# A change to a kernel

A Trainium2 kernel in Tile. Each change is traced through the code before it is run; then its result is given, and at the end why.

## The inputs

From the reference program:

~~~python
D_MODEL = 1024
BATCH = 1
SEQ = 512
DEPTH = 1
EPS = 1e-6
A_HEAD_DIM = 64
A_HEADS_PER_GROUP = 4
A_GROUPS = ((128, 1), (512, 4), (2048, 16))
A_HEADS = A_HEADS_PER_GROUP * len(A_GROUPS)
A_WIDTH = A_HEADS * A_HEAD_DIM
A_OUT = A_HEADS_PER_GROUP * A_HEAD_DIM
A_ROT_DIM = A_HEAD_DIM // 4
A_ROPE_THETA = 500000.0
B_HEADS = 8
B_NOPE = 64
B_ROPE = 32
B_QK = B_NOPE + B_ROPE
B_V = 64
B_Q_RANK = 512
B_KV_RANK = 256
B_ROPE_THETA = 10000.0
B_BLOCK = 128
B_OUT = B_HEADS * B_V
D_FF = 4 * D_MODEL
IN_A = 3 * A_WIDTH
IN_B = B_Q_RANK + B_KV_RANK + B_ROPE
IN_G = 2 * D_MODEL
IN_TOTAL = IN_A + IN_B + IN_G
CHUNK = 64
Q_BLOCK = 128
NEG_BIG = -1e30
EXP_CLIP = 60.0
D_MIX = D_MODEL
N_MIXERS = 4
GROUP_W = D_MIX // N_MIXERS
S5_CH = 16
S5_GROUPS = GROUP_W // S5_CH
S5_STATE = 64
S5_DT_MIN = 1e-3
S5_DT_MAX = 1e-1
HG_HEADS = 4
HG_DH = GROUP_W // HG_HEADS
FOX_HEADS = 4
FOX_DH = GROUP_W // FOX_HEADS
ML_HEADS = 4
ML_DH = GROUP_W // ML_HEADS
ML_CONV = 4
F32 = jnp.float32
def setup_inputs(seed=0):
    out = dict(first_inputs(seed))
    for name, value in second_inputs(seed + 1).items():
        if name != "x":
            out[name + "_2"] = value
    return out
def setup_inputs(seed=0):
    import zlib
    import numpy as np
    out = dict(_drawn_inputs(seed))
    spreads = {}
    factors = {'b_gate': 7.981,
     's5_lambda_re_2': 64.0,
     's5_c_re_2': 2.726,
     'mix_gain_2': 5.301,
     'ln_mix_pre_2': 3.481,
     'ln_mix_post_2': 4.694,
     'ln_ffn_pre_2': 4.369,
     'ln_ffn_post_2': 22.994,
     's5_b_re_2': 2.791,
     's5_b_im_2': 2.947,
     's5_c_im_2': 5.696}
    for name, (base, spread) in spreads.items():
        noise = np.random.default_rng([zlib.crc32(name.encode()), seed]).standard_normal(out[name].shape)
        drawn = base * np.exp(spread * noise) if base else spread * noise
        out[name] = jnp.asarray(drawn.astype(out[name].dtype))
    for name, factor in factors.items():
        out[name] = (out[name] * factor).astype(out[name].dtype)
    return out
~~~

## The kernel

This version passes the check below. Parts that the changes do not touch are left out, as marked.

~~~python
import math
from contextlib import ExitStack, contextmanager
import numpy as np
import concourse.bass as bass
import concourse.tile as tile
from concourse import mybir
from concourse._compat import with_exitstack
F32 = mybir.dt.float32
F32R = mybir.dt.float32r
BF16 = mybir.dt.bfloat16
U32 = mybir.dt.uint32
I32 = mybir.dt.int32
AF = mybir.ActivationFunctionType
OP = mybir.AluOpType
AX = mybir.AxisListType
D = 1024
T = 512
KD = D // 128
EPS = 1e-6
# ... lines 20 to 25 stand in the diff
    def rows(k0, n):
        return [128 * (k0 + i) for i in range(n)]
    for g in range(3):
        for nm in ("q", "k", "v"):
# ... lines 30 to 37 stand in the diff
        for h in range(2):
            u["uq", hh, h] = ("mla_w_uq", rows(2 * h, 2), list(range(384 * hh, 384 * hh + 384)))
    for hh in range(2):
        u["ukv", hh] = ("mla_w_ukv", rows(0, 2), list(range(512 * hh, 512 * hh + 512)))
    for m in range(16):
        u["G", m] = ("w_in", rows(0, 8), list(range(3104 + 128 * m, 3232 + 128 * m)))
# ... lines 44 to 51 left out
    for m in range(8):
        for k in range(4):
            u["ff2", m, k] = ("w_ff2", rows(8 * k, 8), list(range(128 * m, 128 * m + 128)))
    for nm, c0 in (("s5u", 0), ("hq", 256), ("hf", 512), ("fq", 1280), ("fk", 1536), ("mq", 2052), ("mk", 2308)):
        for m in range(2):
            u[nm, m] = ("w_in_2", rows(0, 8), list(range(c0 + 128 * m, c0 + 128 * m + 128)))
    for nm, c0 in (("hi", 768), ("hg", 1024), ("fv", 1792), ("mv", 2564), ("mo", 2820)):
# ... lines 59 to 75 stand in the diff
_o = 0
for _k, (_w, _r, _c) in UNITS.items():
# ... lines 78 to 94 left out
def _rope(tok, theta, rot):
    half = rot // 2
# ... lines 97 to 101 left out
def _consts():
# ... lines 103 to 110 left out
    kk = np.arange(256)[None, :]
# ... lines 112 to 114 left out
    ms = [np.where(o, 0.0, NEG) for o in ok]
# ... lines 116 to 142 left out
def pack(inp):
# ... lines 144 to 146 left out
    for k, (w, r, c) in UNITS.items():
# ... lines 148 to 150 left out
        c0 = c[0]
# ... lines 152 to 181 left out
def program(ctx: ExitStack, tc: tile.TileContext, A, out, dbg=None, blocks=(1, 2)):
    nc = tc.nc
    PE, ACT, DVE, POOL = nc.tensor, nc.scalar, nc.vector, nc.gpsimd
# ... lines 185 to 190 stand in the diff
        pass
    @contextmanager
    def phase(name, **bufs):
        with ExitStack() as st:
            CTX.bufs = bufs
            for a, n in (("cp", "c"), ("sp", "s"), ("up", "u")):
# ... lines 197 to 202 stand in the diff
    def mps():
        return psum.tile([128, 512], F32, name="mps", tag="mps", bufs=4)
    def small(n, nm="s", bufs=8, p=128):
        return CTX.sp.tile([p, n], F32, name=nm, tag=f"s{nm}", bufs=bufs)
    pv = cp.tile([128, NPV], F32, name="pv")
# ... lines 208 to 218 left out
    identb = cp.tile([128, 128], BF16, name="identb")
    POOL.tensor_copy(identb, ident)
    eps = cp.tile([128, 1], F32, name="eps")
    POOL.memset(eps, EPS)
# ... lines 223 to 239 stand in the diff
        return v(hi), v(lo)
    def mm3(ps, w, x, first, last):
        PE.matmul(ps, lhsT=w[0], rhs=x[0], start=first, stop=False)
        PE.matmul(ps, lhsT=w[0], rhs=x[1], start=False, stop=False)
        PE.matmul(ps, lhsT=w[1], rhs=x[0], start=False, stop=last)
    def split(src, scale=None, tag="u", nm="sp"):
        hi, lo = u(nm + "h", F32R, tag=tag), u(nm + "l", F32R, tag=tag)
        if scale is None:
            ACT.copy(hi, src)
            DVE.tensor_tensor(lo, src, hi.bitcast(F32), op=OP.subtract)
        else:
# ... lines 251 to 290 stand in the diff
        w = small(32, "rsq", 6)
        xh, t = w[0:m, 0:c], w[0:m, 16:16 + c]
        DVE.tensor_scalar(xh, src, 1.0 / n, EPS, op0=OP.mult, op1=OP.add)
        DVE.tensor_scalar(t.bitcast(I32), xh.bitcast(I32), 1, None, op0=OP.logical_shift_right)
        DVE.tensor_scalar(dst.bitcast(I32), t.bitcast(I32), -1.0, 1597463007.0, op0=OP.mult, op1=OP.add)
        DVE.tensor_scalar(xh, xh, -0.5, None, op0=OP.mult)
        for _ in range(3):
            DVE.tensor_tensor(t, dst, dst, op=OP.mult)
            DVE.tensor_tensor(t, t, xh, op=OP.mult)
            DVE.scalar_tensor_tensor(dst, t, 1.5, dst, op0=OP.add, op1=OP.mult)
    def spread(r, n=4):
        ps = mps()
        for i in range(n):
            PE.matmul(ps[:, 128 * i:128 * i + 128], lhsT=r[:, i:i + 1].to_broadcast([128, 128]), rhs=ident,
                      start=True, stop=True)
        return ps
# ... lines 307 to 319 stand in the diff
        t = small(256, "rope", 3)[0:m]
        t1 = t[:, 0:h * rot].rearrange("p (h r) -> p h r", h=h)
        t2 = t[:, h * rot:2 * h * rot].rearrange("p (h r) -> p h r", h=h)
        b = lambda a: a[:, None, :].to_broadcast([m, h, a.shape[1]])
        eng.tensor_tensor(t1, X, b(tab[:, 0:rot]), op=OP.mult)
        eng.tensor_tensor(t2[:, :, 0:half], X[:, :, half:rot], b(tab[:, rot:rot + half]), op=OP.mult)
        eng.tensor_tensor(t2[:, :, half:rot], X[:, :, 0:half], b(tab[:, rot + half:2 * rot]), op=OP.mult)
        eng.tensor_tensor(X, t1, t2, op=OP.add)
    def tokpick(g, j):
        if g == 0:
            return lambda a: a[:, 128 * j:128 * j + 128]
        return lambda a: a[:, j:T:4]
    def mix1(H):
        xs = []
        ssx = SumSq()
# ... lines 335 to 337 left out
        def shpick(b):
            lo, hi = max(128 * b - 64, 0), min(128 * b + 64, T)
            return lambda a: a[:, lo:hi]
        picks = [tokpick(g, j) for g in range(2) for j in range(4)] + [shpick(b) for b in range(5)]
# ... lines 342 to 344 left out
        rsq(r_tm[0:64, 8:13:4], rps[0:64, 8:13:4], D)
        rsq(r_tm[:, 9:12], rps[:, 9:12], D)
        RX = u("RX")
        ACT.copy(RX, spread(r_tm))
        OG = {}
# ... lines 350 to 363 stand in the diff
                rc = 8 + j if g == 0 else 4 + j
                ACT.activation(v[0:m], ps[0:m, 0:256], AF.Copy, scale=r_tm[0:m, rc:rc + 1])
                if g == 0:
                    kp = small(32, "kp", 2)
                    ACT.activation(kp[0:m], ps[0:m, 256:288], AF.Copy, scale=r_tm[0:m, rc:rc + 1])
                    o = COFF["ropeS"][0]
                    rope(kp[0:m, None, :], cst[0:m, o + 64 * j:o + 64 * j + 64], 32, POOL)
                    tp = mps()
                    PE.transpose(tp[0:32, 0:m], kp[0:m], ident[0:m, 0:m])
                    t0 = max(128 * j - 64, 0)
                    ACT.copy(kpeT[:, t0:t0 + m], tp[0:32, 0:m])
# ... lines 375 to 381 stand in the diff
                tpv = tp.rearrange("p (a j t) -> p a j t", a=2, j=2)
# ... lines 383 to 389 stand in the diff
                    ACT.activation(t, ps[:, 0:256], AF.Copy, scale=r_tm[:, 4 * (g > 0) + j:4 * (g > 0) + j + 1])
                    o = COFF["ropeA"][0] + 32 * (4 * (g > 0) + j)
                    rope(t.rearrange("p (h d) -> p h d", h=4)[:, :, 0:16], cst[:, o:o + 32], 16, POOL)
                    for a in range(2):
                        PE.transpose(tpv[:, a, jj, :], t[:, 128 * a:128 * a + 128], ident)
                for a in range(2):
                    dst = res[a][:, 256 * jp:256 * jp + 256]
                    (ACT.copy if a == 0 else DVE.tensor_copy)(dst, tpv[:, a].rearrange("p j t -> p (j t)"))
            return res
        def attn_a(g, QT, KT, V):
            st = small(32, "st", 3)
            stv = st.rearrange("p (j e) -> p j e", j=4)
            OG[g] = [u("og"), u("og")]
            def blocks(j):
                if g:
                    return [(128 * j, 128, V[j])]
                lo, hi = max(128 * j - 64, 0), min(128 * j + 192, T)
                mid = 128 * j + 64
                return [(lo, mid - lo, V[j]), (mid, hi - mid, V[j + 1])]
            step = 1 if g == 0 else 2
            for j0 in range(0, 4, step):
                js = range(j0, j0 + step)
                nb = len(blocks(j0))
                W = sum(x[1] for x in blocks(j0))
                mo = 256 * min(j0, 2) if g == 0 else 768 + 128 * (g - 1)
                po = mps()
                pov = po[:, 0:256 * step].rearrange("p (a j t) -> p a j t", a=2, j=step)
                for e in range(2):
                    rr = slice(64 * e, 64 * e + 64)
                    S = mps()
                    P = u("P")
                    tp = mps()
                    PT = u("PT")
                    Sv, Pv = (x.rearrange("p (j a k) -> p j a k", j=step, a=2)[:, :, :, 0:W] for x in (S, P))
                    tpv, PTv = (x.rearrange("p (j a b q) -> p j a b q", j=step, a=2, b=nb) for x in (tp, PT))
                    for jj, j in enumerate(js):
                        k0 = blocks(j)[0][0]
# ... lines 427 to 464 left out
        def combine_a():
# ... lines 466 to 487 left out
            OA = []
            for a in range(2):
                o = None
                for g in range(3):
# ... lines 492 to 497 left out
                                      rhs=ident, start=True, stop=True)
                    DVE.tensor_tensor(OG[g][a], ps, OG[g][a], op=OP.mult)
                    if g:
                        POOL.tensor_tensor(OG[0][a], OG[0][a], OG[g][a], op=OP.add)
                dump(f"oa{a}", OG[0][a])
                OA.append(split(OG[0][a], nm="oa"))
            return OA
        V0 = proj_v(0)
        Q0 = proj_qk(0, "q")
        K0 = proj_qk(0, "k")
# ... lines 508 to 515 stand in the diff
        zps = mps()
        for c in range(2):
            for j in range(4):
                PE.matmul(zps[:, 4 * c + j:4 * c + j + 1], lhsT=ssz[c].t[:, 128 * j:128 * j + 128],
                          rhs=ones[:, 0:1], start=True, stop=True)
        rho = CTX.cp.tile([128, 8], F32, name="rho")
        r2 = small(4, "r2", 1)
        DVE.tensor_tensor(r2, r_tm[:, 0:4], r_tm[:, 0:4], op=OP.mult)
        for c in range(2):
            DVE.tensor_tensor(rho[:, 4 * c:4 * c + 4], zps[:, 4 * c:4 * c + 4], r2, op=OP.mult)
            rsq(rho[:, 4 * c:4 * c + 4], rho[:, 4 * c:4 * c + 4], (512, 256)[c])
            DVE.tensor_tensor(rho[:, 4 * c:4 * c + 4], rho[:, 4 * c:4 * c + 4], r_tm[:, 0:4], op=OP.mult)
        for g in (1, 2):
            V = proj_v(g)
            Q = proj_qk(g, "q")
            K = proj_qk(g, "k")
            attn_a(g, Q, K, V)
        OA = combine_a()
# ... lines 534 to 547 stand in the diff
                tv = t.rearrange("p (h d) -> p h d", h=4)
                rope(tv[:, :, 64:96], cst[:, o:o + 64], 32, DVE)
                tp = mps()
                for h in range(4):
                    PE.transpose(tp[0:96, 128 * h:128 * h + 128], tv[:, h, :], ident)
# ... lines 553 to 565 stand in the diff
                v = v2[:, 256 * (j % 2):256 * (j % 2) + 256].rearrange("p (h d) -> p h d", h=4)
                pv_ = ps.rearrange("p (h d) -> p h d", h=4)
                ACT.activation(t, pv_[:, :, 0:64], AF.Copy, scale=rho[:, 4 + j:5 + j])
                DVE.tensor_scalar(v, pv_[:, :, 64:128], rho[:, 4 + j:5 + j], None, op0=OP.mult)
                Vb.append(v)
                tp = mps()
                for h in range(4):
                    PE.transpose(tp[0:64, 128 * h:128 * h + 128], t[:, h, :], ident)
                for h in range(4):
                    (ACT.copy if h % 2 else DVE.tensor_copy)(kT[h][0:64, 128 * j:128 * j + 128],
                                                             tp[0:64, 128 * h:128 * h + 128])
            for a in range(2):
                rl = small(8, "rl", 2)
                po = mps()
                for i in range(4):
                    for e in range(2):
                        h = 2 * a + e
                        S = mps()
                        PE.matmul(S, lhsT=qT[h][0:96, 128 * i:128 * i + 128], rhs=kT[h][0:96, :],
                                  start=True, stop=True)
                        mx = small(1, "mxb", 6)
                        DVE.tensor_reduce(mx, S, axis=AX.X, op=OP.max)
                        DVE.tensor_scalar(mx, mx, -sB, None, op0=OP.mult)
                        P = u("P")
                        ACT.activation(P, S, AF.Exp, scale=sB, bias=mx, accum_out=rl[:, 2 * i + e:2 * i + e + 1])
                        tp = mps()
# ... lines 592 to 598 left out
                DVE.reciprocal(rl, rl)
                lb = mps()
                for i in range(4):
                    for e in range(2):
                        PE.matmul(lb[64 * e:64 * e + 64, 128 * i:128 * i + 128],
                                  lhsT=rl[:, 2 * i + e:2 * i + e + 1].to_broadcast([128, 64]),
                                  rhs=ident, start=True, stop=True)
                ob = u("ob")
                ACT.copy(ob, lb)
                DVE.tensor_tensor(ob, po, ob, op=OP.mult)
                dump(f"ob{2 * hh + a}", ob)
                OB.append(split(ob, nm="ob"))
        hb = CTX.cp.tile([128, 16], F32, name="hb")
# ... lines 612 to 619 stand in the diff
            gates.append(gt)
# ... lines 621 to 685 stand in the diff
        nc.scalar.dma_start(out=p2[:, 0:ow], in_=A["p2"][:, 0:ow])
        nc.scalar.dma_start(out=wglu, in_=A["p2"][:, ow:ow + 512])
# ... lines 688 to 696 left out
        nc.scalar.dma_start(out=hm, in_=A["hm"])
# ... lines 698 to 723 stand in the diff
            return ts, [ts[j // 2][:, 256 * (j % 2):256 * (j % 2) + 256] for j in range(4)]
        SOt, SO = two("so")
        G = CTX.cp.tile([128, 4, 12], F32, name="G")
        for j, ps in tm("mo", 268):
            ACT.activation(SO[j], ps[:, 0:256], AF.Tanh, scale=rh[:, j:j + 1])
# ... lines 729 to 733 left out
        ACT.activation(LS, LS, AF.Exp, scale=-1.0)
        ACT.activation(LS, LS, AF.Ln, bias=1.0)
        DVE.scalar_tensor_tensor(LS2, G, 0.0, LS, op0=OP.min, op1=OP.subtract)
# ... lines 737 to 763 left out
        ACT.activation(EM, EM, AF.Exp, scale=-1.0)
# ... lines 765 to 793 left out
        _, HV = two("hv")
        for j, ps in tm("hi"):
# ... lines 796 to 801 left out
        for j, ps in tm("hg"):
# ... lines 803 to 891 left out
        def headnorm(O, mul, extra, gi, nm):
# ... lines 893 to 907 left out
            res = []
# ... lines 909 to 920 left out
        for j in range(4):
            po = mps()
            for h in range(4):
# ... lines 924 to 933 left out
                if j >= 2:
                    for s in range(2):
                        full.append((S256[e, s][:, 256 * m + 128 * (j - 2):256 * m + 128 * (j - 2) + 128], s))
                for i, (l, vj) in enumerate(full):
                    PE.matmul(o, lhsT=l, rhs=HV[vj][:, hd], start=False, stop=(i == len(full) - 1))
            ACT.copy(HOj[j], po[:, 0:256])
# ... lines 940 to 946 stand in the diff
            o, _ = P2OFF["conv"]
            cw = lambda i: p2[:, o + 4 * (2 * half + m) + i:o + 4 * (2 * half + m) + i + 1]
            y, th = u("cy"), u("cth")
            ACT.activation(y, zp[:, 0:512], AF.Copy, scale=cw(0))
# ... lines 951 to 958 left out
        for j, ps in tm("mv"):
            POOL.memset(MV[j][:, :, 64:65], 1.0)
            ACT.activation(MV[j][:, :, 0:64], ps[:, 0:256].rearrange("p (h d) -> p h d", h=4), AF.Copy,
                           scale=rt[:, j:j + 1])
# ... lines 963 to 985 left out
        for j in range(4):
            po = mps()
# ... lines 988 to 999 left out
        half = CTX.cp.tile([128, 1], F32, name="half")
# ... lines 1001 to 1004 left out
        for nm, lst, r1, r2, sg in (("fq", fq, 64, 96, 1.0), ("fk", fk, 96, 64, -1.0)):
# ... lines 1006 to 1019 left out
        for j, ps in tm("fv"):
            ACT.activation(FV[j], ps[:, 0:256], AF.Copy, scale=rt[:, j:j + 1])
        FO, FOj = two("fo")
        for i in range(4):
            n = 128 * i + 128
            po = mps()
            fl = small(4, "fl", 3)
            for h in range(4):
                S = mps()
                PE.matmul(S[:, 0:n], lhsT=fq[h][0:97, 128 * i:n], rhs=fk[h][0:97, 0:n], start=True, stop=False)
                PE.matmul(S[:, 128 * i:n], lhsT=identb, rhs=maskb[:, 1024:1152], start=False, stop=True)
                mx = small(1, "mxf", 6)
# ... lines 1032 to 1047 left out
        def cmul(re, im, ar, ai, br, bi, t, eng=POOL):
# ... lines 1049 to 1054 left out
        sc = CTX.cp.tile([128, 32, 8], F32, name="s5s")
# ... lines 1056 to 1061 left out
        DVE.tensor_tensor(mag, lr, dt, op=OP.mult)
        rho4, uph = nx(), (nx(), nx())
        ACT.activation(rho4, mag, AF.Exp, scale=4.0)
        ACT.activation(mag, mag, AF.Exp)
        DVE.tensor_tensor(ang, li, dt, op=OP.mult)
# ... lines 1067 to 1090 left out
        DVE.tensor_tensor(den, lr, lr, op=OP.mult)
        DVE.tensor_tensor(w0, li, li, op=OP.mult)
        DVE.tensor_tensor(den, den, w0, op=OP.add)
        DVE.reciprocal(den, den)
        DVE.tensor_scalar(am1, pw[1][0], -1.0, None, op0=OP.add)
        DVE.tensor_tensor(w0, am1, lr, op=OP.mult)
        DVE.tensor_tensor(w1, pw[1][1], li, op=OP.mult)
        DVE.tensor_tensor(w0, w0, w1, op=OP.add)
        DVE.tensor_tensor(cf[0], w0, den, op=OP.mult)
        DVE.tensor_tensor(w0, pw[1][1], lr, op=OP.mult)
        DVE.tensor_tensor(w1, am1, li, op=OP.mult)
        DVE.tensor_tensor(w0, w0, w1, op=OP.subtract)
        DVE.tensor_tensor(cf[1], w0, den, op=OP.mult)
# ... lines 1104 to 1107 left out
        bb = u("s5b")
# ... lines 1109 to 1115 left out
        def pad(dst, i, src, neg=False):
# ... lines 1117 to 1149 left out
        for hb in range(2):
# ... lines 1151 to 1164 left out
            od, _ = P2OFF["d"]
# ... lines 1166 to 1173 left out
        CT = [[u("ct") for _ in range(2)] for _ in range(2)]
# ... lines 1175 to 1183 left out
        ts = [u("s5u"), u("s5u")]
        for s_ in range(7):
            n = 1 << s_
            for hb in range(2):
                f = lambda t: t.rearrange("p (b c) -> p b c", b=4)
                src = [f(CT[c][hb])[:, :, 0:n] for c in range(2)]
                dst = [f(CT[c][hb])[:, :, n:2 * n] for c in range(2)]
                pb = [cur[c][:, 4 * hb:4 * hb + 4, None].to_broadcast([128, 4, n]) for c in range(2)]
# ... lines 1192 to 1205 left out
        for hb in range(2):
# ... lines 1207 to 1213 left out
            C, S = CT[0][hb], CT[1][hb]
# ... lines 1215 to 1245 left out
        for m in range(2):
            ps = mps()
            for k in range(2):
                PE.matmul(ps, lhsT=wg[:, k, 128 * m:128 * m + 128], rhs=gf[k], start=(k == 0), stop=(k == 1))
            y = u("ya")
            ACT.activation(y, ps, AF.Tanh, scale=0.5)
# ... lines 1252 to 1258 stand in the diff
        DVE.tensor_scalar(hg_, pvc("mix_gain_2", 0, 2), 0.5, None, op0=OP.mult)
        YA = []
        for m in range(2):
            DVE.tensor_tensor(ya[m], ya[m], RA, op=OP.mult)
            YA.append(split(ya[m], hg_[:, m:m + 1], nm="ya"))
            if dbg is not None:
                dt_ = u("dump")
# ... lines 1266 to 1331 stand in the diff
def kernel(**inputs):
# ... lines 1333 to 1344 left out
~~~

## The check

Each version is built for the chip and then run in the instruction-level simulator with its race detector on. The run must end, and the outputs must be finite and agree with the reference within bounds. A version can fail by a data race, a semaphore race, a deadlock, NaN or inf, wrong values, a read of memory that it has not written, or a refusal by the build. The simulator fills memory that was never written with NaN and refuses most reads of bytes that still belong to an earlier tile. Tile gives a tile its slot at its first write; tiles of one tag take their slots in the order in which the code first writes them, while other ready work may be reordered; a deadlock over slots is found when the kernel is built.

## Change 1, to the kernel above

~~~diff
--- before.py
+++ after.py
@@ -20,6 +20,8 @@
 NEG = -1e30
 D_FF = 4096
 D_FF2 = 2816
+TMK = {256: ((0, 4), (4, 4)), 268: ((0, 3), (3, 3), (6, 2)), 288: ((0, 3), (3, 3), (6, 2)),
+       384: ((0, 2), (2, 2)), 512: ((0, 2),)}
 def _units():
     u = {}
     qkv = {"q": 0, "k": 768, "v": 1536}
@@ -30,8 +32,8 @@
             c = list(range(qkv[nm] + 256 * g, qkv[nm] + 256 * g + 256))
             if nm == "v" and g == 0:
                 c += list(range(3072, 3104))
-            for h in range(2):
-                u[f"A{nm}{g}", h] = ("w_in", rows(4 * h, 4), c)
+            for h, (k0, n) in enumerate(TMK[len(c)]):
+                u[f"A{nm}{g}", h] = ("w_in", rows(k0, n), c)
     for m in range(6):
         u["Bz", m] = ("w_in", rows(0, 8), list(range(2304 + 128 * m, 2432 + 128 * m)))
     for hh in range(2):
@@ -59,17 +61,16 @@
         c = list(range(c0, c0 + 256))
         if nm == "mo":
             c += list(range(2048, 2052)) + list(range(3076, 3084))
-        for h in range(2):
-            u[nm, h] = ("w_in_2", rows(4 * h, 4), c)
+        for h, (k0, n) in enumerate(TMK[len(c)]):
+            u[nm, h] = ("w_in_2", rows(k0, n), c)
     for m in range(8):
         u["out2", m] = ("w_out_2", rows(0, 8), list(range(128 * m, 128 * m + 128)))
     for m in range(22):
         u["gate", m] = ("w_ffn_gate_2", rows(0, 8), list(range(128 * m, 128 * m + 128)))
         u["up", m] = ("w_ffn_up_2", rows(0, 8), list(range(128 * m, 128 * m + 128)))
     for m in range(8):
-        for h in range(2):
-            u["down", m, h, 0] = ("w_ffn_down_2", rows(11 * h, 6), list(range(128 * m, 128 * m + 128)))
-            u["down", m, h, 1] = ("w_ffn_down_2", rows(11 * h + 6, 5), list(range(128 * m, 128 * m + 128)))
+        for h, n in enumerate((8, 8, 6)):
+            u["down", m, h] = ("w_ffn_down_2", rows(8 * h, n), list(range(128 * m, 128 * m + 128)))
     return u
 UNITS = _units()
 UOFF = {}
@@ -185,6 +186,7 @@
     cp = ctx.enter_context(tc.tile_pool(name="cst", bufs=1))
     wpool = ctx.enter_context(tc.tile_pool(name="w", bufs=1))
     hpool = ctx.enter_context(tc.tile_pool(name="h", bufs=1))
+    xpool = ctx.enter_context(tc.tile_pool(name="xs", bufs=1))
     psum = ctx.enter_context(tc.tile_pool(name="ps", bufs=1, space=bass.MemoryType.PSUM))
     dram = ctx.enter_context(tc.tile_pool(name="scr", bufs=1, space=bass.MemoryType.DRAM))
     class CTX:
@@ -197,6 +199,8 @@
                 setattr(CTX, a, st.enter_context(tc.tile_pool(name=f"{n}_{name}", bufs=1, reuse_waits="tile")))
             yield
     def u(nm="u", dt=F32, tag="u"):
+        if tag == "xs":
+            return xpool.tile([128, 512], dt, name=nm, tag=tag, bufs=16)
         return CTX.up.tile([128, 512], dt, name=nm, tag=tag, bufs=CTX.bufs[tag])
     def acc():
         return psum.tile([128, 512], F32, name="acc", tag="acc", bufs=4)
@@ -223,17 +227,17 @@
     def pvc(k, i=0, n=1):
         o, _ = PV[k]
         return pv[:, o + i:o + i + n]
-    alt = [0]
+    WB = (3, 5)
     def wunit(*key):
         if len(key) == 1:
             key = key[0]
         w, r, c = UNITS[key]
         nk, n = len(r), len(c)
-        raw = wpool.tile([128, 1152], F32, name="wraw", tag="wraw", bufs=3)[:, 0:nk * n]
+        raw = wpool.tile([128, 1024], F32, name="wraw", tag="wraw", bufs=WB[0])[:, 0:nk * n]
         o = UOFF[key]
         nc.sync.dma_start(out=raw, in_=A["wp"][o:o + 128 * nk * n].rearrange("(p n) -> p n", p=128))
-        hi = wpool.tile([128, 1152], F32R, name="whi", tag="whi", bufs=4)[:, 0:nk * n]
-        lo = wpool.tile([128, 1152], F32R, name="wlo", tag="wlo", bufs=4)[:, 0:nk * n]
+        hi = wpool.tile([128, 1024], F32R, name="whi", tag="whi", bufs=WB[1])[:, 0:nk * n]
+        lo = wpool.tile([128, 1024], F32R, name="wlo", tag="wlo", bufs=WB[1])[:, 0:nk * n]
         ACT.copy(hi, raw)
         DVE.tensor_tensor(lo, raw, hi.bitcast(F32), op=OP.subtract)
         v = lambda t: t.rearrange("p (k n) -> p k n", k=nk)
@@ -251,40 +255,86 @@
             ACT.activation(hi, src, AF.Copy, scale=scale)
             DVE.scalar_tensor_tensor(lo, src, scale, hi.bitcast(F32), op0=OP.mult, op1=OP.subtract)
         return hi, lo
-    def lin_fm(xs, units, col, sel=lambda k: (0, k)):
-        ps = acc()
+    ALL = slice(0, T)
+    HALF = (slice(0, 256), slice(256, 512))
+    def wtile(keys, col=0):
+        parts = []
+        for key in keys:
+            hi, lo = wunit(key)
+            parts += [(hi[:, k, col:col + 128], lo[:, k, col:col + 128]) for k in range(hi.shape[1])]
+        return parts
+    def lin(ps, w, xs, ts=ALL):
         n = len(xs)
         for k in range(n):
-            ui, kk = sel(k)
-            wh, wl = units[ui]
-            mm3(ps, (wh[:, kk, col:col + 128], wl[:, kk, col:col + 128]), xs[k], k == 0, k == n - 1)
+            mm3(ps, w[k], (xs[k][0][:, ts], xs[k][1][:, ts]), k == 0, k == n - 1)
+    def lin_fm(xs, keys, col=0):
+        ps = acc()
+        lin(ps, wtile(keys, col), xs)
         return ps
-    def lin_tm(ps, xs, pick, units, per, c0, n):
+    def layer(ms, keys, xs, sink, first=0, last=0, done=None):
+        n = len(xs)
+        head, body, tail = ms[:first], ms[first:len(ms) - last], ms[len(ms) - last:]
+        ws = {m: wtile(keys(m)) for m in head}
+        for ts in HALF if head else ():
+            pss = {m: acc()[:, 0:256] for m in head}
+            for k in range(n):
+                for m in head:
+                    mm3(pss[m], ws[m][k], (xs[k][0][:, ts], xs[k][1][:, ts]), k == 0, k == n - 1)
+            for m in head:
+                sink(m, pss[m], ts)
+        for m in body:
+            ps = acc()
+            lin(ps, wtile(keys(m)), xs)
+            sink(m, ps, ALL)
+        ws = {m: wtile(keys(m)) for m in tail}
+        for ts in HALF if tail else ():
+            for m in tail:
+                ps = acc()[:, 0:256]
+                lin(ps, ws[m], xs, ts)
+                sink(m, ps, ts)
+            done(ts)
+    def lin_tm(ps, xs, pick, w, c0, n):
         K = len(xs)
         for k in range(K):
-            wh, wl = units[k // per]
-            kk = k % per
+            wh, wl = w[k]
             xh, xl = pick(xs[k][0]), pick(xs[k][1])
-            mm3(ps, (xh, xl), (wh[:, kk, c0:c0 + n], wl[:, kk, c0:c0 + n]), k == 0, k == K - 1)
+            mm3(ps, (xh, xl), (wh[:, c0:c0 + n], wl[:, c0:c0 + n]), k == 0, k == K - 1)
+    def wrows(nm, n):
+        parts = []
+        for h in range(len(TMK[n])):
+            hi, lo = wunit(nm, h)
+            parts += [(hi[:, k], lo[:, k]) for k in range(hi.shape[1])]
+        return parts
     class SumSq:
         def __init__(self):
-            self.t = None
-        def add(self, src, eng=None):
+            self.t, self.seen, self.extra = None, set(), []
+        def add(self, src, ts=ALL, eng=None, keep=False):
+            if self.t is None:
+                self.t = u("ss")
+            n = (ts.start, ts.stop)
+            if n == (0, T) and not self.seen:
+                self.seen = {(0, T), (0, 256), (256, 512)}
+                ACT.activation(self.t, src, AF.Square)
+                return
+            if n not in self.seen:
+                self.seen.add(n)
+                ACT.activation(self.t[:, ts], src, AF.Square)
+                return
             s = u("sq")
-            ACT.activation(s, src, AF.Square)
-            if self.t is None:
-                self.t = s
+            ACT.activation(s[:, ts], src, AF.Square)
+            if keep:
+                self.extra.append(s)
             else:
-                (eng or DVE).tensor_tensor(self.t, self.t, s, op=OP.add)
-        def sums(self, picks=None, extra=()):
+                (eng or DVE).tensor_tensor(self.t[:, ts], self.t[:, ts], s[:, ts], op=OP.add)
+        def sums(self, picks=None, ts=ALL):
             ps = mps()
-            ts = [self.t] + list(extra)
-            picks = picks or [lambda a, j=j: a[:, 128 * j:128 * j + 128] for j in range(4)]
+            src = [self.t] + self.extra
+            picks = picks or [lambda a, t=t: a[:, t:t + 128] for t in range(ts.start, ts.stop, 128)]
             for i, p in enumerate(picks):
-                for n, t in enumerate(ts):
+                for n, t in enumerate(src):
                     a = p(t)
                     PE.matmul(ps[0:a.shape[1], i:i + 1], lhsT=a, rhs=ones[:, 0:1], start=(n == 0),
-                              stop=(n == len(ts) - 1))
+                              stop=(n == len(src) - 1))
             return ps[:, 0:len(picks)]
     def rsq(dst, src, n):
         m, c = dst.shape
@@ -307,13 +357,48 @@
     def dump(name, ap, dst=None):
         if dbg is not None and name in dbg:
             nc.gpsimd.dma_start(out=dbg[name] if dst is None else dst(dbg[name]), in_=ap)
-    def post(ys, ss, H, gk):
-        r = small(4, "rpost", 2)
-        rsq(r, ss.sums(), D)
-        R = spread(r)
-        for m in range(8):
-            DVE.tensor_tensor(ys[m], ys[m], R, op=OP.mult)
-            DVE.scalar_tensor_tensor(H[m], ys[m], pvc(gk, m), H[m], op0=OP.mult, op1=OP.add)
+    class Post:
+        def __init__(self, H, gk, pre=None):
+            self.H, self.gk, self.pre, self.ss = H, gk, pre, SumSq()
+            self.ys = [u("y") for _ in range(8)]
+        def sink(self, m, ps, ts, part=None):
+            y = self.ys[m][:, ts]
+            if part is None:
+                ACT.copy(y, ps)
+                self.ss.add(ps, ts, POOL if m < 6 else DVE)
+            else:
+                DVE.tensor_tensor(y, ps, part, op=OP.add)
+                self.ss.add(y, ts, POOL if m < 6 else DVE)
+        def done(self, ts):
+            j0, n = ts.start // 128, (ts.stop - ts.start) // 128
+            r = small(4, "rpost", 4)[:, 0:n]
+            sums = self.ss.sums(ts=ts)
+            if self.pre is None:
+                rsq(r, sums, D)
+            else:
+                p = self.pre[:, j0:j0 + n]
+                q = small(4, "rpost2", 4)[:, 0:n]
+                DVE.tensor_tensor(q, p, p, op=OP.mult)
+                DVE.tensor_tensor(q, q, sums, op=OP.mult)
+                rsq(r, q, D)
+                DVE.tensor_tensor(r, r, p, op=OP.mult)
+            R = spread(r, n)[:, 0:128 * n]
+            for m in range(8):
+                y, h = self.ys[m][:, ts], self.H[m][:, ts]
+                DVE.tensor_tensor(y, y, R, op=OP.mult)
+                DVE.scalar_tensor_tensor(h, y, pvc(self.gk, m), h, op0=OP.mult, op1=OP.add)
+    def prenorm(H, gk, want):
+        xs = [(u("xh", F32R, tag="xs"), u("xl", F32R, tag="xs")) for _ in range(KD)]
+        ss = SumSq()
+        for ts in HALF:
+            for k in range(KD):
+                h, g = H[k][:, ts], pvc(gk, k)
+                hi, lo = xs[k][0][:, ts], xs[k][1][:, ts]
+                ACT.activation(hi, h, AF.Copy, scale=g)
+                DVE.scalar_tensor_tensor(lo, h, g, hi.bitcast(F32), op0=OP.mult, op1=OP.subtract)
+                ss.add(h, ts, POOL)
+            want(ts, ss.sums(ts=ts))
+        return xs
     def rope(X, tab, rot, eng):
         m, h = X.shape[0:2]
         half = rot // 2
@@ -350,14 +435,14 @@
         scr = dram.tile([3, T, 8], F32, name="scr")
         kpeT = u("kpeT")[0:32]
         def proj_v(g):
-            us = [wunit(f"Av{g}", h) for h in range(2)]
+            us = wrows(f"Av{g}", 288 if g == 0 else 256)
             nt = 5 if g == 0 else 4
             n = 288 if g == 0 else 256
             V = []
             for j in range(nt):
                 ps = acc()
                 m = 64 if g == 0 and j in (0, 4) else 128
-                lin_tm(ps[0:m, 0:n], xs, shpick(j) if g == 0 else tokpick(g, j), us, 4, 0, n)
+                lin_tm(ps[0:m, 0:n], xs, shpick(j) if g == 0 else tokpick(g, j), us, 0, n)
                 if j % 2 == 0:
                     vt = u("va")
                 v = vt[:, 256 * (j % 2):256 * (j % 2) + 256]
@@ -375,7 +460,7 @@
                 V.append(v)
             return V
         def proj_qk(g, nm):
-            us = [wunit(f"A{nm}{g}", h) for h in range(2)]
+            us = wrows(f"A{nm}{g}", 256)
             res = [u(f"{nm}T"), u(f"{nm}T")]
             for jp in range(2):
                 tp = mps()
@@ -383,7 +468,7 @@
                 for jj in range(2):
                     j = 2 * jp + jj
                     ps = acc()
-                    lin_tm(ps[:, 0:256], xs, tokpick(g, j), us, 4, 0, 256)
+                    lin_tm(ps[:, 0:256], xs, tokpick(g, j), us, 0, 256)
                     if jj == 0:
                         tt = u("tm")
                     t = tt[:, 256 * jj:256 * jj + 256]
@@ -508,8 +593,7 @@
         attn_a(0, Q0, K0, V0)
         zs, ssz = [], [SumSq(), SumSq()]
         for m in range(6):
-            un = wunit("Bz", m)
-            ps = lin_fm(xs, [un], 0)
+            ps = lin_fm(xs, [("Bz", m)])
             sc = pvc("mla_q_norm", m) if m < 4 else pvc("mla_kv_norm", m - 4)
             zs.append(split(ps, sc, nm="z"))
             ssz[m // 4].add(ps)
@@ -534,14 +618,17 @@
         sB = 96 ** -0.5
         OB = []
         for hh in range(2):
-            uq = [wunit("uq", hh, h) for h in range(2)]
+            uq = []
+            for h in range(2):
+                hi, lo = wunit("uq", hh, h)
+                uq += [(hi[:, k], lo[:, k]) for k in range(2)]
             qT = [u("qT") for _ in range(4)]
             kT = [u("kT") for _ in range(4)]
             Vb = []
             for j in range(4):
                 pick = tokpick(0, j)
                 ps = acc()
-                lin_tm(ps[:, 0:384], zs[0:4], pick, uq, 2, 0, 384)
+                lin_tm(ps[:, 0:384], zs[0:4], pick, uq, 0, 384)
                 t = u("tmb")[:, 0:384]
                 ACT.activation(t, ps[:, 0:384], AF.Copy, scale=rho[:, j:j + 1])
                 o = COFF["ropeB"][0] + 64 * j
@@ -553,13 +640,14 @@
                 for h in range(4):
                     (ACT.copy if h % 2 else DVE.tensor_copy)(qT[h][0:96, 128 * j:128 * j + 128],
                                                              tp[0:96, 128 * h:128 * h + 128])
-            ukv = [wunit("ukv", hh)]
+            hi, lo = wunit("ukv", hh)
+            ukv = [(hi[:, k], lo[:, k]) for k in range(2)]
             for h in range(4):
                 POOL.tensor_copy(kT[h][64:96, :], kpeT)
             for j in range(4):
                 pick = tokpick(0, j)
                 ps = acc()
-                lin_tm(ps, zs[4:6], pick, ukv, 2, 0, 512)
+                lin_tm(ps, zs[4:6], pick, ukv, 0, 512)
                 if j % 2 == 0:
                     t2, v2 = u("tmk"), u("vb")
                 t = t2[:, 256 * (j % 2):256 * (j % 2) + 256].rearrange("p (h d) -> p h d", h=4)
@@ -612,8 +700,7 @@
         DVE.tensor_scalar(hb, pvc("b_gate", 0, 16), 0.5, None, op0=OP.mult)
         gates = []
         for m in range(16):
-            un = wunit("G", m)
-            ps = lin_fm(xs, [un], 0)
+            ps = lin_fm(xs, [("G", m)])
             gt = u("gt", tag="gate")
             DVE.tensor_tensor(gt, ps, RX, op=OP.mult)
             ACT.activation(gt, gt, AF.Tanh, scale=0.5, bias=hb[:, m:m + 1])
@@ -621,65 +708,51 @@
         mix = []
         for m in range(8):
             if m % 4 == 0:
-                ua = [wunit("oa", m // 4)]
+                ua = wunit("oa", m // 4)
             if m % 2 == 0:
-                ub = [wunit("ob", m // 2)]
-            pa = lin_fm(OA, ua, 128 * (m % 4))
-            pb = lin_fm(OB, ub, 128 * (m % 2))
+                ub = wunit("ob", m // 2)
+            cut = lambda w, c: [(w[0][:, k, c:c + 128], w[1][:, k, c:c + 128]) for k in range(w[0].shape[1])]
+            pa, pb = acc(), acc()
+            lin(pa, cut(ua, 128 * (m % 4)), OA)
+            lin(pb, cut(ub, 128 * (m % 2)), OB)
             ta, tb = gates[m], gates[8 + m]
             DVE.scalar_tensor_tensor(ta, ta, 1.0, pa, op0=OP.add, op1=OP.mult)
             DVE.scalar_tensor_tensor(tb, tb, 1.0, pb, op0=OP.add, op1=OP.mult)
             POOL.tensor_tensor(ta, ta, tb, op=OP.add)
-            mix.append(split(ta, 0.5, tag="xs", nm="mx"))
-        ys, ss = [], SumSq()
-        for m in range(8):
-            un = wunit("out", m)
-            ps = lin_fm(mix, [un], 0)
-            y = u("y")
-            DVE.tensor_copy(y, ps)
-            ss.add(ps, POOL)
-            ys.append(y)
-        post(ys, ss, H, "norm_mix_post")
-        for m in range(8):
-            dump(f"h1_{m}", H[m])
+            mix.append(split(ta, 0.5, tag="gate", nm="mx"))
+        po = Post(H, "norm_mix_post")
+        layer(list(range(8)), lambda m: [("out", m)], mix, po.sink, last=4, done=po.done)
     def ffn1(H):
-        hs, ssh = [], SumSq()
-        for k in range(KD):
-            hs.append(split(H[k], pvc("norm_mlp_pre", k), tag="xs", nm="h"))
-            ssh.add(H[k], POOL)
-        r = small(4, "rpost", 2)
-        DVE.tensor_scalar(r, ssh.sums(), 1.0 / D, EPS, op0=OP.mult, op1=OP.add)
-        DVE.reciprocal(r, r)
-        R2 = u("R2")
-        ACT.copy(R2, spread(r))
-        part = []
-        ys, ss = [], SumSq()
-        for half in range(2):
-            hid = []
-            for m in range(16):
-                un = wunit("ff1", 16 * half + m)
-                ps = lin_fm(hs, [un], 0)
-                a = u("relu")
-                ACT.activation(a, ps, AF.Relu)
-                hi, lo = u("hidh", F32R, tag="gate"), u("hidl", F32R)
-                ACT.activation(hi, a, AF.Square)
-                POOL.tensor_tensor(a, a, a, op=OP.mult)
-                DVE.tensor_tensor(lo, a, hi.bitcast(F32), op=OP.subtract)
-                hid.append((hi, lo))
-            for m in range(8):
-                us = [wunit("ff2", m, 2 * half + k) for k in range(2)]
-                ps = lin_fm(hid, us, 0, sel=lambda k: (k // 8, k % 8))
-                if half == 0:
-                    y = u("part")
+        r2 = CTX.cp.tile([128, 4], F32, name="r2f")
+        def want(ts, sums):
+            r = r2[:, ts.start // 128:ts.stop // 128]
+            DVE.tensor_scalar(r, sums, 1.0 / D, EPS, op0=OP.mult, op1=OP.add)
+            DVE.reciprocal(r, r)
+        hs = prenorm(H, "norm_mlp_pre", want)
+        hid = {}
+        def sink(m, ps, ts):
+            if m not in hid:
+                hid[m] = u("hidh", F32R, tag="hid"), u("hidl", F32R, tag="hid")
+            hi, lo = (t[:, ts] for t in hid[m])
+            a = u("relu")[:, ts]
+            ACT.activation(a, ps, AF.Relu)
+            ACT.activation(hi, a, AF.Square)
+            POOL.tensor_tensor(a, a, a, op=OP.mult)
+            DVE.tensor_tensor(lo, a, hi.bitcast(F32), op=OP.subtract)
+        po = Post(H, "norm_mlp_post", r2)
+        for g in range(4):
+            ms = list(range(8 * g, 8 * g + 8))
+            layer(ms, lambda m: [("ff1", m)], hs, sink, first=0 if g else 4)
+            xs = [hid[m] for m in ms]
+            def out_sink(m, ps, ts):
+                y = po.ys[m][:, ts]
+                if g == 0:
                     ACT.copy(y, ps)
-                    part.append(y)
+                elif g < 3:
+                    DVE.tensor_tensor(y, ps, y, op=OP.add)
                 else:
-                    y = part[m]
-                    DVE.tensor_tensor(y, ps, y, op=OP.add)
-                    DVE.tensor_tensor(y, y, R2, op=OP.mult)
-                    ss.add(y, POOL)
-                    ys.append(y)
-        post(ys, ss, H, "norm_mlp_post")
+                    po.sink(m, ps, ts, part=y)
+            layer(list(range(8)), lambda m: [("ff2", m, g)], xs, out_sink, last=4 if g == 3 else 0, done=po.done)
     def mix2(H):
         ow, _ = P2OFF["wglu"]
         p2, wglu = CTX.cp.tile([128, ow], F32, name="p2"), u("wglu")
@@ -698,26 +771,25 @@
         def pc(k):
             o, n = P2OFF[k]
             return p2[:, o:o + n]
-        xs, ssx = [], SumSq()
-        for k in range(KD):
-            xs.append(split(H[k], pvc("ln_mix_pre_2", k), tag="xs", nm="x2"))
-            ssx.add(H[k])
         rt = CTX.cp.tile([128, 4], F32, name="rt2")
-        rsq(rt, ssx.sums(), D)
         rh = CTX.cp.tile([128, 4], F32, name="rh2")
-        DVE.tensor_scalar(rh, rt, 0.5, None, op0=OP.mult)
         RX = u("RX2")
-        ACT.copy(RX, spread(rt))
+        def want(ts, sums):
+            j = slice(ts.start // 128, ts.stop // 128)
+            rsq(rt[:, j], sums, D)
+            DVE.tensor_scalar(rh[:, j], rt[:, j], 0.5, None, op0=OP.mult)
+            ACT.copy(RX[:, ts], spread(rt[:, j], 2)[:, 0:256])
+        xs = prenorm(H, "ln_mix_pre_2", want)
         def fm(nm, m):
-            ps = lin_fm(xs, [wunit(nm, m)], 0)
+            ps = lin_fm(xs, [(nm, m)])
             t = u(nm)
             DVE.tensor_tensor(t, ps, RX, op=OP.mult)
             return t
         def tm(nm, n=256):
-            us = [wunit(nm, h) for h in range(2)]
+            us = wrows(nm, n)
             for j in range(4):
                 ps = acc()
-                lin_tm(ps[:, 0:n], xs, tokpick(0, j), us, 4, 0, n)
+                lin_tm(ps[:, 0:n], xs, tokpick(0, j), us, 0, n)
                 yield j, ps
         def two(nm):
             ts = [u(nm), u(nm)]
@@ -940,7 +1012,7 @@
         YB = headnorm(HO, lambda o, i: DVE.tensor_tensor(o, o, SGt[i], op=OP.mult),
                       rh[:, :, None].to_broadcast([128, 4, 4]), 2, "yb")
         def conv(nm, m, half):
-            ps = lin_fm(xs, [wunit(nm, m)], 0)
+            ps = lin_fm(xs, [(nm, m)])
             zp = CTX.sp.tile([128, 515], F32, name="zp", tag="zp", bufs=2)
             POOL.memset(zp[:, 0:3], 0.0)
             DVE.tensor_tensor(zp[:, 3:515], ps, RX, op=OP.mult)
@@ -1252,7 +1324,7 @@
             DVE.scalar_tensor_tensor(y, y, 1.0, gf[m], op0=OP.add, op1=OP.mult)
             ssa.add(y)
             ya.append(y)
-        r = small(4, "rpost", 2)
+        r = small(4, "rpost", 4)
         rsq(r, ssa.sums(), 4 * 256)
         RA = spread(r)
         hg_ = CTX.cp.tile([128, 2], F32, name="hgain")
@@ -1266,66 +1338,60 @@
                 ACT.activation(dt_, ya[m], AF.Copy, scale=hg_[:, m:m + 1])
                 dump(f"ya{m}", dt_)
         mix = YA + YB + YC + YD
-        ys, ss = [], SumSq()
-        for m in range(8):
-            ps = lin_fm(mix, [wunit("out2", m)], 0)
-            y = u("y")
-            DVE.tensor_copy(y, ps)
-            ss.add(ps, POOL)
-            ys.append(y)
-        post(ys, ss, H, "ln_mix_post_2")
+        po = Post(H, "ln_mix_post_2")
+        layer(list(range(8)), lambda m: [("out2", m)], mix, po.sink, last=4, done=po.done)
     def ffn2(H):
-        hs, ssh = [], SumSq()
-        for k in range(KD):
-            hs.append(split(H[k], pvc("ln_ffn_pre_2", k), tag="xs", nm="h"))
-            ssh.add(H[k], POOL)
-        r = small(4, "rpost", 2)
-        rsq(r, ssh.sums(), D)
+        rt = CTX.cp.tile([128, 4], F32, name="rf2")
         R = u("R3")
-        ACT.copy(R, spread(r))
-        part = []
-        ys, ss = [], SumSq()
-        for hf_ in range(2):
-            hid = []
-            for m in range(11):
-                pg = lin_fm(hs, [wunit("gate", 11 * hf_ + m)], 0)
-                pu = lin_fm(hs, [wunit("up", 11 * hf_ + m)], 0)
-                a = u("sil")
-                DVE.tensor_tensor(a, pg, R, op=OP.mult)
+        def want(ts, sums):
+            j = slice(ts.start // 128, ts.stop // 128)
+            rsq(rt[:, j], sums, D)
+            ACT.copy(R[:, ts], spread(rt[:, j], 2)[:, 0:256])
+        hs = prenorm(H, "ln_ffn_pre_2", want)
+        hid, sil = {}, {}
+        def sink(key, ps, ts):
+            nm, m = key
+            if nm == "gate":
+                a = u("sil")[:, ts]
+                DVE.tensor_tensor(a, ps, R[:, ts], op=OP.mult)
                 ACT.activation(a, a, AF.Silu)
-                DVE.tensor_tensor(a, a, pu, op=OP.mult)
-                hi, lo = u("hidh", F32R, tag="gate"), u("hidl", F32R)
-                ACT.copy(hi, a)
-                DVE.tensor_tensor(lo, a, hi.bitcast(F32), op=OP.subtract)
-                hid.append((hi, lo))
-            for m in range(8):
-                us = [wunit("down", m, hf_, k) for k in range(2)]
-                ps = lin_fm(hid, us, 0, sel=lambda k: (k // 6, k % 6))
-                if hf_ == 0:
-                    y = u("part")
+                sil[m, ts.start] = a
+                return
+            if m not in hid:
+                hid[m] = u("hidh", F32R, tag="hid"), u("hidl", F32R, tag="hid")
+            hi, lo = (t[:, ts] for t in hid[m])
+            a = sil.pop((m, ts.start))
+            DVE.tensor_tensor(a, a, ps, op=OP.mult)
+            ACT.copy(hi, a)
+            DVE.tensor_tensor(lo, a, hi.bitcast(F32), op=OP.subtract)
+        po = Post(H, "ln_ffn_post_2", rt)
+        for g, n in enumerate((8, 8, 6)):
+            ms = list(range(8 * g, 8 * g + n))
+            layer([(nm, m) for m in ms for nm in ("gate", "up")], lambda key: [key], hs, sink, first=0 if g else 4)
+            xs = [hid[m] for m in ms]
+            def out_sink(m, ps, ts):
+                y = po.ys[m][:, ts]
+                if g == 0:
                     ACT.copy(y, ps)
-                    part.append(y)
+                elif g < 2:
+                    DVE.tensor_tensor(y, ps, y, op=OP.add)
                 else:
-                    y = part[m]
-                    DVE.tensor_tensor(y, ps, y, op=OP.add)
-                    DVE.tensor_tensor(y, y, R, op=OP.mult)
-                    ss.add(y, POOL)
-                    ys.append(y)
-        post(ys, ss, H, "ln_ffn_post_2")
+                    po.sink(m, ps, ts, part=y)
+            layer(list(range(8)), lambda m: [("down", m, g)], xs, out_sink, last=4 if g == 2 else 0, done=po.done)
     H = []
     for k in range(KD):
         t = hpool.tile([128, 512], F32, name=f"H{k}")
         nc.sync.dma_start(out=t, in_=A["xT"][:, k, :])
         H.append(t)
     if 1 in blocks:
-        with phase("m1", u=30, xs=16, gate=16):
+        with phase("m1", u=27, gate=18):
             mix1(H)
-        with phase("f1", u=32, xs=16, gate=16):
+        with phase("f1", u=24, hid=18):
             ffn1(H)
     if 2 in blocks:
-        with phase("m2", u=29, xs=16, gate=15):
+        with phase("m2", u=28, gate=15):
             mix2(H)
-        with phase("f2", u=34, xs=16, gate=11):
+        with phase("f2", u=24, hid=18):
             ffn2(H)
     for m in range(8):
         nc.sync.dma_start(out=out[:, m, :], in_=H[m])
~~~

### Trace

1. Hunks in order.
 - TMK and `_units`: token-major weights cut into 2 or 3 row chunks; down-projection cut (8, 8, 6).
 - `xpool`: 16 permanent [128, 512] slots for tag "xs".
 - `wunit`: tiles 1152 to 1024 wide; `WB = (3, 5)` buffers.
 - `wtile`, `lin`, `layer`, `lin_tm`, `wrows`: matmul helpers, half-token groups in "acc" banks.
 - `SumSq`: explicit `u("ss")` tile, ranges, new argument order. `sums` loses `extra`.
 - `Post`, `prenorm`: replace `post` and the split loops.
 - mix1: call forms; `mix` splits move from "xs" to "gate".
 - ffn1, mix2, ffn2: rebuilt over `layer`; "hid" tag.
 - Phases: m1 u 30 to 27, gate 16 to 18; f1 u=24 hid=18; m2 u=28 gate=15; f2 u=24 hid=18.

2. Unit widths. Does every unit fit `[128, 1024]`? 256×4 = 1024, 268×3 = 804, 288×3 = 864, uq 2×384 = 768, ukv 2×512 = 1024, G and ff1 8×128 = 1024, down at most 8×128 = 1024. Row chunks (0,3),(3,3),(6,2) cover 8 rows; (8,8,6) covers 22. The printed units fit.

3. Weight slots. How many hi/lo pairs are held at once? `layer` with first=4 or last=4 holds four units; `wrows` holds at most three; "whi" and "wlo" have five each. A raw tile is released after the copy and the subtract. No cycle forms here.

4. PSUM in `layer`. The head opens four groups, `pss = {m: acc()[:, 0:256] for m in head}`, interleaved over k. Each is a separate "acc" tile of 2 KiB, one whole bank, so one group's `start` cannot clear another's bits; the Trainium skill's PSUM page limits that clearing to the bank holding the output. Acc has 4 buffers and the head needs exactly 4; the second half waits for the sinks, which need no more acc. In ffn2 the head keys are gate0, up0, gate1, up1, so `sil.pop((m, ts.start))` finds its entry for each half.

5. `SumSq`. First full add: seen is filled, `self.t` written. First half add: (0,256) written; a later m adds `s[:, ts]`. In the tail of `Post`, m=0..3 arrive as ALL and mark all three ranges, so m=4..7 halves go to the add branch. `sums(ts=...)` then reads only columns of the finished half. In `prenorm` both halves are written separately at k=0. Every read column has a writer. POOL adds only SBUF tiles; the squares that read PSUM run on ACT. Lines 335 to 337 and 342 to 344, which may call `add` and `sums`, are left out.

6. Gate tag in mix1, 18 slots. Sixteen gates are live; the split of m=0 takes slots 17 and 18. After it gates[0] and gates[8] have had their last readers, so two slots come free for m=1, and likewise to m=7. Slots come from a free pool, so this closes.

7. The "u" tag in m1, now 27. Does the longest-lived set fit? Count at entry to `for hh in range(2)`:
 - `zs.append(split(ps, sc, nm="z"))` for m in 0..5, default tag "u": 12 tiles. Both hh trips read `zs[0:4]` and `zs[4:6]`, so all 12 live through hh=0.
 - `OA.append(split(OG[0][a], nm="oa"))` for two a: 4 tiles, read only in the `lin(pa, ...)` loop at the end.
 - `RX = u("RX")`: 1, read by the gates later.
 - `kpeT = u("kpeT")[0:32]`: 1, read again in hh=1 by `POOL.tensor_copy(kT[h][64:96, :], kpeT)`.
 The sum is 18.

8. Trip hh=0, query part. j=0: `t = u("tmb")` takes 19, and the copies to `qT[h][0:96, ...]` take 4 more: 23. Each tmb is released after its transposes. After j=3: 18 + 4 = 22.

9. Trip hh=0, key part. `kT[h][64:96, :]` is first written for h=0..3: 26. At j=0, `t2, v2 = u("tmk"), u("vb")`: the ACT write to `t` gives t2 slot 27, the last. The write to v2 wants a 28th. Can something free one? t2's last reader is j=1's transpose, and j=1's writes to t2 need no new slot, so j=1's t2 part may be run ahead if the scheduler permits. Then t2 is released and v2 takes it: 26 + 1 = 27.

10. Middle trip, j=2. `j % 2 == 0`, so a new t2 and v2 are made. The write to the new t2 needs slot 28. Candidates for release, one by one:
 - The first v2 is in Vb, consumed by the attention stage; its exact matmul lines (592 to 598) are left out, but S, which precedes any P, uses `rhs=kT[h][0:96, :]`, all 512 columns.
 - kT columns 256 to 511 of rows 0:64 come from j=2 and j=3, through transposes of the blocked t2.
 - qT[0..3] are read by that same S.
 - zs and kpeT await hh=1, whose tmb, qT and kT have first writes later in the same tag, behind this t2.
 - OA and RX await gates and mix, which come after OB; OB's tiles are also later "u" tiles.
 Even if the first v2 were never read by anything, 26 fixed tiles plus the new t2 would be the full 27, and P and PT would then be needed together on top of 26: 28.

11. Cross-check against the old constant, 30. In hh=0 with Vb complete: 26 + 2 = 28, and then `P = u("P")` and its PT (the latter's line is left out here, but the block in attn_a uses the same pair) reach 30. During j=2 the peak is 26 + 2 v2 + 1 t2 = 29. So the old count matches the need exactly, and the change relieves none of it: the "xs" tiles already had their own tag, `zs`, `OA`, `qT`, `kT` and v2 keep tag "u", and only mix's splits moved, from "xs" to "gate". Three fewer slots cannot hold the set.

12. Space. "w" grows from 11×4608 = 50688 to 13×4096 = 53248 bytes, 2560 more; m1 goes from 62 to 61 big tiles with xs counted, 2048 less; the small rpost tags grow slightly. The total cannot be formed since constants are partly left out. A refusal for space is possible but not shown.

13. Remaining places. f1: ys 8, ss 1, and transient sq and relu fit in 24; hid holds 16 of 18, with the next group's excess waiting for matmuls already earlier in order. f2 adds R and sil and also fits. m2's u=28 cannot be counted from the printed lines. `Post.done` multiplies q by p² before `rsq` and scales by p, consistent with the deferred normalisation.

14. Weighing. The slot shortage in m1 holds on every schedule: at j=2 of hh=0 the tmk tile waits for a release that depends on its own data. Slots are resolved when the kernel is built, so the cycle should be met before any value is computed. A space refusal or a hidden call clashing with the new `SumSq` signature ranks behind it. The forecast is a deadlock over "u" slots.

Verdict before the run: it deadlocks (chance of passing: 4 in 100).

### Result

The version deadlocked.

~~~text
DeadlockException: Deadlock detected!
Tile tmk_2568 (needed by I-2570, InstActivation from kernel.py::656) is waiting for a slot of tag 'u' of pool 'u_m1' (bufs=27); all of that tag's slots are held by RX_219, kT_2393, kT_2394, kT_2395, kT_2396, kpeT_227, oah_2337, oah_2373, oal_2338, oal_2374, qT_2389, qT_2390, qT_2391, qT_2392, vb_2531, zh_1031, zh_1069, zh_1107, zh_1144, zh_956, zh_993, zl_1032, zl_1070, zl_1108, zl_1145, zl_957, zl_994.
Tile whi_3546 (needed by I-3548, InstTensorCopy from kernel.py::241) is waiting for a slot of tag 'whi' (without tag= or offset=, a tile's tag is its name) of pool 'w' (bufs=5); all of that tag's slots are held by whi_2927, whi_2933, whi_3063, whi_3478, whi_3512.
Tile wraw_3646 (needed by I-3647, InstDMACopy from kernel.py::238) is waiting for a slot of tag 'wraw' (without tag= or offset=, a tile's tag is its name) of pool 'w' (bufs=3); all of that tag's slots are held by wraw_3544, wraw_3578, wraw_3612.
Tile acc_3003 (needed by I-3004, InstMatmult from kernel.py::246) is waiting for a slot of tag 'acc' (without tag= or offset=, a tile's tag is its name) of pool 'ps' (bufs=4); all of that tag's slots are held by acc_2561, acc_2581, acc_2945, acc_2974.
If the tiles on a line above must be live at the same time, raise bufs= for their tag or give some of them another tag.
  line 1406, in kernel: with tile.TileContext(nc) as tc:
~~~

## Trying a fix

Steps 7 to 11 found this fault. tmk_2568 lacks a "u" slot in u_m1 (bufs=27): RX, kpeT, 4 oa, 12 z, 4 qT, 4 kT and vb_2531 hold all 27. The z tiles can borrow "gate", whose 18 slots serve no printed tile that early; restoring u=30 would cost 6144 bytes.

~~~diff
--- before.py
+++ after.py
@@ -596,5 +596,5 @@
             ps = lin_fm(xs, [("Bz", m)])
             sc = pvc("mla_q_norm", m) if m < 4 else pvc("mla_kv_norm", m - 4)
-            zs.append(split(ps, sc, nm="z"))
+            zs.append(split(ps, sc, tag="gate", nm="z"))
             ssz[m // 4].add(ps)
         zps = mps()
~~~

The 12 z tiles leave "u", so the stuck point needs 16 of 27 slots. In "gate" they take 12 of 18; six gates can follow, and later ones wait only for projections that stand earlier in the code, so no cycle arises. Pool sizes stay as the change set them. The remaining risks are hidden ones: the total space, m2's count cut from 29 to 28, and a fault in the rebuilt layers that the deadlock masked. Chance of passing: 74 in 100.

The patched version passed the check.

The run confirms the cure for the check (the patched version was not run on a chip): with unchanged pool sizes the kernel builds, fits, and gives right values in all four phases, so the forecast's remaining risks did not show. The patch keeps the whole change. It gives up some freedom of overlap: gates after the sixth wait for slots that the z tiles leave. How few "u" slots would do was not tested.

## Why change 1 failed

The rule that decides the case is the one the check states for slots: a tile takes its slot at its first write, and tiles of one tag are first written in code order. A tile that finds every slot of its tag held must wait for a release, and no order of the instructions helps when each holder is needed until after that tile's own data. The phase line `with phase("m1", u=27, gate=18)` set this off; before it, the same printed tile lines of the MLA part had `u=30`, and those three slots protected them.

On a chip. The build stops while the instructions are being ordered, so no program exists and nothing reaches a chip.

The trace in hindsight. The forecast was right. Steps 7 to 10 decided it: 18 tiles at entry, 26 after `qT` and `kT`, and the second `tmk` at j=2 finding no slot. Steps 10 and 11 go too far where they need `P` and `PT` together, and step 11 where it says that the old count matches the need exactly. `PT` is filled in left-out lines, and if it is copied from `tp` in PSUM after all of `P` is transposed, `P` can leave its slot before `PT` takes one. So 30 is a count for the two held together, not a shown minimum; the shortage at `tmk` does not rest on it. The patched version passed with the same pool sizes, so the space that step 12 left open suffices, and so do the counts of step 13 for f1 and f2 and the `u=28` of m2. The left-out lines of steps 2 and 5 held no fault that the check found.

To carry over. When a change lowers `bufs` of a shared tag or puts more live tiles into it, count the tiles live together at the busiest loop trip, and check whether the release of each holder depends on the very tile that is waiting for a slot.
